# A change to a kernel

A Trainium2 kernel in Tile for eight cores. Each change is traced through the code before it is run; then its result is given, and at the end why.

## The inputs

From the reference program:

~~~python
D_MODEL = 1024
BATCH = 1
SEQ = 512
DEPTH = 1
GRID_W = 64
CTX_LEN = 256
EPS = 1e-6
NEG_INF = -1e30
NA_HEADS = 8
NA_HEAD_DIM = 64
NA_WIDTH = NA_HEADS * NA_HEAD_DIM
NA_WIN_ROWS = 8
NA_WIN_COLS = 16
ROPE_THETA = 10000.0
LRU_WIDTH = D_MODEL
LRU_BLOCKS = 8
LRU_BLOCK = LRU_WIDTH // LRU_BLOCKS
LRU_CONV = 4
LRU_C = 8.0
N_GROUPS = 4
EXPERTS_PER_GROUP = 8
N_EXPERTS = N_GROUPS * EXPERTS_PER_GROUP
TOP_K = 2
D_EXPERT = 512
MOE_BLOCK = 256
K_OFF = 0
V_OFF = K_OFF + NA_WIDTH
LX_OFF = V_OFF + NA_WIDTH
CTX_COLS = LX_OFF + LRU_WIDTH
Q_OFF = CTX_COLS
LG_OFF = Q_OFF + NA_WIDTH
GA_OFF = LG_OFF + LRU_WIDTH
GB_OFF = GA_OFF + D_MODEL
PROJ_COLS = GB_OFF + D_MODEL
kernel_name = 'hybrid_natten_rglru_hmoe_dit_block'
~~~

The reference program's inputs, by name, type and shape, before any split over the cores:

~~~text
x: bfloat16 [1, 512, 1024]
c: bfloat16 [1, 1024]
ctx: bfloat16 [1, 256, 1024]
c_ctx: bfloat16 [1024]
w_mod: bfloat16 [1, 1024, 6144]
b_mod: bfloat16 [1, 6144]
g_mix: bfloat16 [1, 1024]
g_ffn: bfloat16 [1, 1024]
w_in: bfloat16 [1, 1024, 5632]
rpb: bfloat16 [1, 8, 15, 31]
conv_w: bfloat16 [1, 4, 1024]
conv_b: bfloat16 [1, 1024]
lru_wa: bfloat16 [1, 2, 8, 128, 128]
lru_ba: bfloat16 [1, 2, 1024]
lru_wx: bfloat16 [1, 2, 8, 128, 128]
lru_bx: bfloat16 [1, 2, 1024]
lru_lambda: bfloat16 [1, 2, 1024]
w_up_attn: bfloat16 [1, 512, 1024]
w_up_lru: bfloat16 [1, 1024, 1024]
w_out: bfloat16 [1, 1024, 1024]
router_group_w: bfloat16 [1, 1024, 4]
router_group_b: bfloat16 [1, 4]
router_expert_w: bfloat16 [1, 1024, 32]
router_expert_b: bfloat16 [1, 32]
expert_w_gate: bfloat16 [1, 32, 1024, 512]
expert_w_up: bfloat16 [1, 32, 1024, 512]
expert_w_down: bfloat16 [1, 32, 512, 1024]
g_final: bfloat16 [1024]
~~~

## The kernel

This version passes the check below.

~~~python
from contextlib import ExitStack
import ml_dtypes
import numpy as np
from concourse import mybir
import concourse.bass as bass
from concourse.kernels.custom_comms.mesh import (
    tile_mesh_allgather_device,
    tile_mesh_alltoall_device,
)
BF = mybir.dt.bfloat16
F32 = mybir.dt.float32
F16 = mybir.dt.float16
I32 = mybir.dt.int32
ALU = mybir.AluOpType
ACT = mybir.ActivationFunctionType
AX = mybir.AxisListType
GROUPS = [list(range(8))]
EPS = 1e-6
C = 64
SHARE = {}
for _names in (
    ("xt", "gates", "erz"), ("wmod", "gx"), ("hT", "xs"),
    ("av", "w1_2"), ("a2", "w3_2"), ("ix", "ye"), ("mm", "w2_2"), ("uu", "w2_3"),
    ("wo0", "w1_3"), ("wo1", "w3_3"), ("early", "w2_1"), ("ea", "eh"), ("el", "part"), ("w3_0", "of"),
    ("junk0", "lg", "junk2"), ("junk1", "g2", "xo"), ("wKQ", "hs", "gxh", "xnT", "ye2"), ("wLX", "ysrc"), ("pe", "ez1"), ("gatei", "tg"), ("pT", "x2f", "xf"),
    ("wLG", "yT"), ("wGA", "x1h"), ("wGB", "tmpf"), ("wua", "hid"), ("gg", "wrf"), ("cs", "x2"),
    ("t12", "wul"), ("dg", "wrh"), ("bm", "wrg"), ("krot", "xh"), ("qrot", "zs"), ("mask", "wrl"), ("xlp", "olru"),
):
    for _n in _names:
        SHARE[_n] = _names[0]
def input_shard_spec():
    ax = ("core_a", "core_b", "hbm")
    return {
        "rpb": (None, ax, None, None),
        "conv_w": (None, None, ax),
        "conv_b": (None, ax),
        "lru_wa": (None, None, ax, None, None),
        "lru_wx": (None, None, ax, None, None),
        "lru_ba": (None, None, ax),
        "lru_bx": (None, None, ax),
        "lru_lambda": (None, None, ax),
        "w_up_attn": (None, None, ax),
        "w_up_lru": (None, None, ax),
    }
def _tables():
    t = np.arange(512)
    row, col = t % 8, t // 8
    inv = 10000.0 ** (-np.arange(16, dtype=np.float32) / 16)
    cs = np.zeros((128, 2, 512), np.float32)
    for part, scl in ((0, 1.0), (64, 0.125)):
        for half, pos in enumerate((row, col)):
            ang = inv[:, None].astype(np.float32) * pos[None, :].astype(np.float32)
            for s in range(2):
                o = part + half * 32 + s * 16
                cs[o:o + 16, 0] = np.cos(ang) * scl
                cs[o:o + 16, 1] = np.sin(ang) * (-scl if s == 0 else scl)
    cs = cs.reshape(128, 1024).astype(np.float16)
    mask = np.zeros((128, 3, 32, 8), np.float32)
    cl = 15 - np.arange(128) // 8
    for v, (i, base) in enumerate(((0, 0), (1, 8), (3, 32))):
        cq = 16 * i + cl
        st = np.clip(cq - 8, 0, 48)
        cp = base + np.arange(32)
        ok = (cp[None] >= st[:, None]) & (cp[None] < st[:, None] + 16)
        mask[:, v] = np.where(ok, 0.0, -1e30)[:, :, None]
    mask = mask.reshape(128, 768).astype(ml_dtypes.bfloat16)
    ident = np.eye(128, dtype=np.float32)
    tri = (np.arange(128)[:, None] < np.arange(128)[None, :]).astype(np.float32)
    swap = np.zeros((128, 128), np.float32)
    swap[np.arange(128), np.arange(128) ^ 16] = 1.0
    iota = np.tile(np.arange(1, 5 * C + 1, dtype=np.float32), (128, 1))
    off = np.tile(np.arange(4, dtype=np.float32) * C, (128, 4))
    iota = np.concatenate([iota, off + 1, 3 * C - off], 1)
    c16 = np.concatenate([ident, tri, np.ones((128, 128), np.float32), swap, iota], 1).astype(np.float16)
    return cs, mask, c16
def kernel(tc, ins, outs):
    nc = tc.nc
    pid = nc.partition_id()
    tile_t = pid // 2
    half = pid % 2
    cs_np, mask_np, c16_np = _tables()
    out = outs[0]
    V, A, P, T, S = nc.vector, nc.scalar, nc.gpsimd, nc.tensor, nc.sync
    def behind(ins_, *events):
        for ev in events:
            tc.add_manual_dep(ins_.ins, ev.ins.name, mybir.DependencyInfo(mybir.DependencyClass.Sync, mybir.DependencyReason.DATA), reason="pace")
        return ins_
    with ExitStack() as stack:
        sb = stack.enter_context(tc.sbuf_pool(name="sb", bufs=1))
        pp = stack.enter_context(tc.psum_pool(name="ps", bufs=8))
        dr = stack.enter_context(tc.tile_pool(name="dr", bufs=1, space=bass.MemoryType.DRAM))
        stack.enter_context(tc.manual_schedule())
        G8 = GROUPS
        cur = {}
        def open_block(outs_):
            if cur:
                cur["cm"].__exit__(None, None, None)
                cur.clear()
            if outs_:
                cur["cm"] = tc.collective(replica_groups=G8, shared_outs=outs_, sems=len(outs_))
                cur["cc"] = cur["cm"].__enter__()
                cur["n"] = 0
        def send(dst, src, **kw):
            cc = cur["cc"]
            sem = cc.sems[cur["n"]]
            cur["n"] += 1
            inc = cc.remote_dma_broadcast_einops(dst, src, remote_sem=sem, **kw)
            cc.wait_inc(sem, inc, acquire=[dst])
        def gather_(dst, src):
            send(dst, src, repeat="R p c -> S p R c")
        def a2a_(dst, src):
            send(dst, src, rearrange="R P S F -> S P R F")
        def t_(name, shape, dt):
            return sb.tile(shape, dt, name=name, tag=SHARE.get(name, name))
        def ps_(shape, dt=F32):
            return pp.tile(shape, dt, name="ps", tag="ps")
        PACE = [5.0]
        chain = []
        gate = []
        def ld(out_, in_, cost=0.8):
            d = S.dma_start(out=out_, in_=in_)
            if gate:
                behind(d, gate.pop())
            total = 0.0
            for prev, c_ in reversed(chain):
                total += c_
                if total > PACE[0]:
                    behind(d, prev)
                    break
            chain.append((d, cost))
            return d
        nhalf = t_("nhalf", [128, 8], F32)
        V.memset(nhalf[:], -0.5)
        onesf = t_("onesf", [1, 128], F32)
        V.memset(onesf[:], 1.0)
        warm = t_("warm", [128, 1], F32)
        A.activation(warm[:], nhalf[:, 0:1], ACT.Tanh)
        cT = t_("cT", [128, 8, 2], BF)
        ld(cT[:, :, 0], ins["c"][0].rearrange("(k p) -> p k", p=128), 0.45)
        ld(cT[:, :, 1], ins["c_ctx"].rearrange("(k p) -> p k", p=128), 0.45)
        lam = t_("lam", [128, 2], BF)
        ld(lam[:], ins["lru_lambda"][0].rearrange("d p -> p d"), 0.11)
        wmod = t_("wmod", [128, 6144], BF)
        wm1 = wmod[:, 0:2048].rearrange("p (k f) -> p k f", k=8)
        wm2 = wmod[:, 2048:6144].rearrange("p (k f) -> p k f", k=8)
        xt = t_("xt", [128, 6, 1024], BF)
        ld(xt[:, 0], ins["x"][0, 0:128, :])
        ld(wm1, ins["w_mod"][0][:, bass.ds(pid * 256, 256)].rearrange("(k p) f -> p k f", p=128), 1.6)
        b1 = t_("b1", [128, 2], BF)
        ld(b1[:], ins["b_mod"][0][bass.ds(pid * 256, 256)].rearrange("(k p) -> p k", p=128), 0.11)
        c16 = t_("c16", [128, 512 + 5 * C + 32], F16)
        tab16 = nc.inline_tensor(c16_np, name="tab_c16")
        for t in range(1, 4):
            ld(xt[:, t], ins["x"][0, t * 128:(t + 1) * 128, :])
            if t == 1:
                ld(c16[:, 0:128], tab16[:, 0:128], 0.2)
        ident, tri, ones, swap, iota = c16[:, 0:128], c16[:, 128:256], c16[:, 256:384], c16[:, 384:512], c16[:, 512:512 + C]
        iota5, off1, off5 = c16[:, 512:512 + 5 * C], c16[:, 512 + 5 * C:528 + 5 * C], c16[:, 528 + 5 * C:544 + 5 * C]
        gmix = t_("gmix", [128, 8], BF)
        ld(gmix[:], ins["g_mix"][0].rearrange("(k p) -> p k", p=128), 0.45)
        xlp = t_("xlp", [128, 515], F16)
        xcp = t_("xcp", [128, 259], F16)
        P.memset(xlp[:, 0:2], 0.0)
        P.memset(xlp[:, 514:515], 0.0)
        P.memset(xcp[:, 0:2], 0.0)
        P.memset(xcp[:, 258:259], 0.0)
        cf = t_("cf", [128, 16], F32)
        cth = t_("cth", [128, 16], F32)
        chi = t_("chi", [128, 8, 2], F16)
        clo = t_("clo", [128, 8, 2], F16)
        cTf = cT[:].rearrange("p a b -> p (a b)")
        A.activation(cth[:], cTf, ACT.Tanh, scale=0.5)
        V.tensor_scalar(out=cth[:], in0=cth[:], scalar1=0.5, scalar2=0.5, op0=ALU.mult, op1=ALU.add)
        V.tensor_tensor(out=cf[:], in0=cth[:], in1=cTf, op=ALU.mult)
        chf, clf = chi[:].rearrange("p a b -> p (a b)"), clo[:].rearrange("p a b -> p (a b)")
        V.tensor_copy(chf, cf[:])
        V.tensor_sub(clf, cf[:], chf)
        sp_m = t_("sp_m", [128, 2], F32)
        lab = t_("lab", [128, 2], F32)
        m_neg = t_("m_neg", [128, 2], F32)
        V.tensor_scalar(out=sp_m[:], in0=lam[:], scalar1=-1.0, scalar2=0.0, op0=ALU.mult, op1=ALU.max)
        V.scalar_tensor_tensor(out=lab[:], in0=lam[:], scalar=-1.0, in1=lam[:], op0=ALU.mult, op1=ALU.min)
        A.activation(lab[:], lab[:], ACT.Exp)
        A.activation(lab[:], lab[:], ACT.Ln, bias=1.0)
        def modmm(w, nchunk, ncol):
            pm = ps_([128, nchunk, ncol])
            for j in range(nchunk):
                for k in range(8):
                    for s, cc in enumerate((chi, clo)):
                        T.matmul(pm[:, j, :], lhsT=w[:, k, j * 128:(j + 1) * 128], rhs=cc[:, k, 0:ncol],
                                 start=(k == 0 and s == 0), stop=(k == 7 and s == 1))
            return pm
        def fill(n, lhsT=None, rhs=None):
            pf = ps_([128, 512])
            for _ in range(n):
                T.matmul(pf[:], lhsT=ident if lhsT is None else lhsT, rhs=c16[:, 0:512] if rhs is None else rhs, start=True, stop=True)
        pm1 = modmm(wm1, 2, 2)
        fill(6, wmod[:, 0:128], wmod[:, 0:512])
        m1 = t_("m1", [128, 2, 2], F32)
        m1_ = V.tensor_tensor(out=m1[:], in0=pm1[:], in1=b1[:].unsqueeze(2).broadcast_to([128, 2, 2]), op=ALU.add)
        e1 = t_("e1", [128, 8, 4], F32)
        e2 = t_("e2", [128, 8, 4], F32)
        ea = t_("ea", [64, 8, 512], F16)
        el = t_("el", [128, 8, 512], F16)
        open_block([e1[:], e2[:], ea[:], el[:]])
        gather_(e1[:], m1[:].rearrange("p a b -> p (a b)"))
        w_in = ins["w_in"][0]
        def win(dst, off, n):
            ld(dst, w_in[:, bass.ds(pid * n + off, n)].rearrange("(k p) f -> p k f", p=128), 0.73 * n / 64)
        wKQ = t_("wKQ", [128, 8, 128], BF)
        wV = t_("wV", [128, 8, 64], BF)
        wLX = t_("wLX", [128, 8, 128], BF)
        gate.append(m1_)
        for t in range(2):
            ld(xt[:, 4 + t], ins["ctx"][0, t * 128:(t + 1) * 128, :])
        win(wLX[:], 1024, 128)
        ld(c16[:, 128:], tab16[:, 128:], 0.5)
        rd = dr.tile([15, 93], BF, name="rd")
        ld(rd[:].rearrange("a (n c) -> a n c", n=3), ins["rpb"][0, 0].unsqueeze(1).broadcast_to([15, 3, 31]), 0.02)
        cw = t_("cw", [128, 4], BF)
        ld(cw[:], ins["conv_w"][0].rearrange("d p -> p d"), 0.2)
        win(wKQ[:, :, 0:64], 0, 64)
        win(wKQ[:, :, 64:128], 2048, 64)
        cb = t_("cb", [128, 1], BF)
        ld(cb[:], ins["conv_b"][0].rearrange("(p o) -> p o", o=1), 0.1)
        bax = t_("bax", [128, 4], BF)
        ld(bax[:, 0:2], ins["lru_ba"][0].rearrange("d p -> p d"), 0.1)
        ld(bax[:, 2:4], ins["lru_bx"][0].rearrange("d p -> p d"), 0.1)
        wax = t_("wax", [128, 4, 128], BF)
        ld(wax[:, 0:2], ins["lru_wa"][0, :, 0].rearrange("d c o -> c d o"), 0.36)
        ld(wax[:, 2:4], ins["lru_wx"][0, :, 0].rearrange("d c o -> c d o"), 0.36)
        cs = t_("cs", [128, 2, 512], F16)
        ld(cs[:].rearrange("p a b -> p (a b)"), nc.inline_tensor(cs_np, name="tab_cs")[:, :])
        win(wV[:], 512, 64)
        toep = t_("toep", [128, 8, 93], BF)
        rdap = rd[:]
        ld(toep[:].rearrange("p a b -> p (a b)")[:, 0:699], bass.AP(rdap.tensor, rdap.offset + 15, [[1, 16], [93, 8], [1, 699]]), 0.52)
        mask = t_("mask", [128, 3, 32, 8], BF)
        ld(mask[:].rearrange("p a b c -> p (a b c)"), nc.inline_tensor(mask_np, name="tab_mask")[:, :], 0.6)
        ld(wm2, ins["w_mod"][0][:, bass.ds(pid * 512 + 2048, 512)].rearrange("(k p) f -> p k f", p=128), 3.1)
        b2 = t_("b2", [128, 4], BF)
        ld(b2[:], ins["b_mod"][0][bass.ds(pid * 512 + 2048, 512)].rearrange("(k p) -> p k", p=128), 0.2)
        wLG = t_("wLG", [128, 8, 128], BF)
        wGA = t_("wGA", [128, 8, 128], BF)
        wGB = t_("wGB", [128, 8, 128], BF)
        win(wLG[:], 2560, 128)
        win(wGA[:], 3584, 128)
        win(wGB[:], 4608, 128)
        w1, w3, w2 = [None] * 4, [None] * 4, [None] * 4
        def load13(e, parts=range(4)):
            if w1[e] is None:
                w1[e] = t_("w1_%d" % e, [128, 8, 512], BF)
                w3[e] = t_("w3_%d" % e, [128, 8, 512], BF)
            for h in parts:
                for w, nm in ((w1[e], "expert_w_gate"), (w3[e], "expert_w_up")):
                    ld(w[:, 2 * h:2 * h + 2], ins[nm][0, bass.ds(pid + 8 * e, 1), h * 256:(h + 1) * 256].rearrange("o (k p) f -> p (o k) f", p=128))
        def load2(e):
            w2[e] = t_("w2_%d" % e, [128, 4, 1024], BF)
            for h in range(4):
                ld(w2[e][:, h], ins["expert_w_down"][0, bass.ds(pid + 8 * e, 1), h * 128:(h + 1) * 128].rearrange("o p f -> p (o f)"))
        load13(0)
        wos = [t_("wo%d" % n, [128, 4, 1024], BF) for n in range(2)]
        for q in range(4):
            ld(wos[q // 4][:, q % 4], ins["w_out"][0][q * 128:(q + 1) * 128])
        wua = t_("wua", [128, 8, 128], BF)[0:64]
        ld(wua, ins["w_up_attn"][0].rearrange("(k p) f -> p k f", p=64), 0.73)
        gffn = t_("gffn", [128, 8], BF)
        ld(gffn[:], ins["g_ffn"][0].rearrange("(k p) -> p k", p=128), 0.45)
        wr = t_("wr", [128, 8, 36], BF)
        ld(wr[:, :, 0:4], ins["router_group_w"][0].rearrange("(k p) f -> p k f", p=128), 0.45)
        ld(wr[:, :, 4:36], ins["router_expert_w"][0].rearrange("(k p) f -> p k f", p=128), 0.45)
        rb = t_("rb", [1, 36], BF)
        ld(rb[:, 0:4], ins["router_group_b"][:, :], 0.02)
        ld(rb[:, 4:36], ins["router_expert_b"][:, :], 0.02)
        gf = t_("gf", [128, 512], BF)
        ld(gf[:], ins["g_final"][bass.ds(half * 512, 512)].unsqueeze(0).broadcast_to([128, 512]), 0.36)
        ss = t_("ss", [128, 6], F32)
        rstd = t_("rstd", [128, 6], F32)
        msq = t_("msq", [128, 6], F32)
        dg = t_("dg", [128, 6, 128], F16)
        def sq(t, eng):
            junk = t_("junk%d" % eng, [128, 1024], F16)
            if eng == 0:
                A.activation(junk[:], xt[:, t], ACT.Square, accum_out=ss[:, t:t + 1])
            else:
                V.scalar_tensor_tensor(out=junk[:], in0=xt[:, t], scalar=1.0, in1=xt[:, t], op0=ALU.mult, op1=ALU.mult, accum_out=ss[:, t:t + 1])
        def ms_(t, n=1):
            V.tensor_scalar(out=msq[:, t:t + n], in0=ss[:, t:t + n], scalar1=1.0 / 1024, scalar2=EPS, op0=ALU.mult, op1=ALU.add)
            P.tensor_tensor(out=rstd[:, t:t + n], in0=msq[:, t:t + n], in1=nhalf[:, 0:n], op=ALU.pow)
        def dg_(t):
            V.tensor_scalar(out=dg[:, t], in0=ident, scalar1=rstd[:, t:t + 1], scalar2=None, op0=ALU.mult)
        pts = [ps_([128, 8, 64]) for k in range(7)]
        def tr(t, ks):
            for k in ks:
                T.matmul(pts[k][:].rearrange("p r c -> p (r c)")[:, t * 128:(t + 1) * 128], lhsT=xt[:, t, k * 128:(k + 1) * 128], rhs=dg[:, t], start=True, stop=True)
        sq(0, 0)
        ms_(0)
        sq(1, 1)
        dg_(0)
        tr(0, range(7))
        ms_(1)
        sq(2, 0)
        sq(3, 1)
        dg_(1)
        tr(1, range(7))
        pts.append(ps_([128, 8, 64]))
        tr(0, (7,))
        tr(1, (7,))
        ms_(2, 2)
        dg_(2)
        dg_(3)
        for k in range(8):
            tr(2, (k,))
            tr(3, (k,))
        V.tensor_add(sp_m[:], sp_m[:], lab[:])
        V.tensor_scalar(out=m_neg[:], in0=sp_m[:], scalar1=-4.0, scalar2=None, op0=ALU.mult)
        A.activation(warm[:], nhalf[:, 0:1], ACT.Tanh)
        sq(4, 0)
        sq(5, 0)
        early = t_("early", [128, 4096], F16)
        hh = early[:, 0:1536].rearrange("p (d c) -> p d c", d=2)
        xcv, kq, qpl = early[:, 1536:2304], early[:, 2304:2816], early[0:64, 2816:3328]
        diag = early[:, 3328:3840].rearrange("p (j c) -> p j c", j=4)
        hT = t_("hT", [128, 8, 768], F16)
        e1v = e1[:].rearrange("p r (j c) -> p (r j) c", c=2)
        G1 = t_("G1", [128, 8, 2], F32)
        V.scalar_tensor_tensor(out=G1[:], in0=e1v[:, 8:16, :], scalar=1.0, in1=gmix[:].unsqueeze(2).broadcast_to([128, 8, 2]), op0=ALU.add, op1=ALU.mult)
        def evac(n, dst, src, g, b):
            if n % 2 == 0:
                V.tensor_scalar(out=dst, in0=src, scalar1=g, scalar2=b, op0=ALU.mult, op1=ALU.add)
            else:
                A.activation(dst, src, ACT.Identity, scale=g, bias=b)
        pLX = ps_([128, 8, 64])
        def lx(k):
            T.matmul(pLX[:], lhsT=wLX[:, k, :], rhs=hT[:, k, 0:512].rearrange("p (c r) -> p r c", r=8), start=k == 0, stop=k == 7)
        def ctx_tr(k2):
            pc = ps_([128, 2, 2, 128])
            for kk in range(2):
                for t in range(2):
                    T.matmul(pc[:, kk, t], lhsT=xt[:, 4 + t, (2 * k2 + kk) * 128:(2 * k2 + kk + 1) * 128], rhs=dg[:, 4 + t], start=True, stop=True)
            return pc
        def ctx_evac(k2, pc):
            for kk in range(2):
                k = 2 * k2 + kk
                evac(k, hT[:, k, 512:768], pc[:, kk].rearrange("p t c -> p (t c)"), G1[:, k, 1:2], e1v[:, k, 1:2])
        cpcs = []
        for k in range(8):
            evac(0 if k in (0, 1, 3, 5) else 1, hT[:, k, 0:512].rearrange("p (c r) -> p r c", r=8), pts[k][:], G1[:, k, 0:1], e1v[:, k, 0:1])
            if k == 0:
                ms_(4, 2)
            if k == 1:
                dg_(4)
                dg_(5)
            lx(k)
            if k in (3, 5, 6, 7):
                cpcs.append(ctx_tr(len(cpcs)))
        pLX = pLX[:].rearrange("p r c -> p (r c)")
        A.activation(xlp[:, 2:514], pLX, ACT.Copy)
        ctx_evac(0, cpcs[0])
        ctx_evac(1, cpcs[1])
        ctx_evac(2, cpcs[2])
        ctx_evac(3, cpcs[3])
        for j in range(4):
            P.tensor_scalar(out=diag[:, j], in0=ident, scalar1=cw[:, j:j + 1], scalar2=None, op0=ALU.mult)
        baxh = t_("baxh", [128, 4], F32)
        P.tensor_scalar(out=baxh[:], in0=bax[:], scalar1=0.5, scalar2=None, op0=ALU.mult)
        base = (0, 8, 24, 32)
        def proj(w, m, lo, hi, natural=False):
            p_ = ps_([m, 8, 64] if natural else [m, hi - lo])
            for k in range(8):
                rhs = hT[:, k, lo:hi]
                if natural:
                    rhs = rhs.rearrange("p (c r) -> p r c", r=8)
                T.matmul(p_[:], lhsT=w[:, k, :], rhs=rhs, start=k == 0, stop=k == 7)
            return p_[:].rearrange("p r c -> p (r c)") if natural else p_[:]
        gates = t_("gates", [128, 2, 768], F32)
        gatei = t_("gatei", [128, 2, 768], F16)
        def gate_lat(gp):
            dst = (gates, gatei)[gp]
            for d in range(2):
                pg_ = ps_([128, 512])
                T.matmul(pg_[:], lhsT=wax[:, 2 * gp + d], rhs=xcv[:, 0:512], start=True, stop=True)
                A.activation(dst[:, d, 0:512], pg_[:], ACT.Tanh, scale=0.5, bias=baxh[:, 2 * gp + d:2 * gp + d + 1])
        def gate_ctx(gp):
            dst = (gates, gatei)[gp]
            pgc = ps_([128, 2, 256])
            for d in range(2):
                T.matmul(pgc[:, d], lhsT=wax[:, 2 * gp + d], rhs=xcv[:, 512:768], start=True, stop=True)
            for d in range(2):
                A.activation(dst[:, d, 512:768], pgc[:, d], ACT.Tanh, scale=0.5, bias=baxh[:, 2 * gp + d:2 * gp + d + 1])
        pKQ_ = ps_([128, 512])
        pKQ = pKQ_[:]
        def kqmm(ks):
            for k in ks:
                T.matmul(pKQ, lhsT=wKQ[:, k, :], rhs=hT[:, k, 0:512], start=k == 0, stop=k == 7)
        kqmm((0, 1))
        pcv = ps_([128, 512])
        for j in range(4):
            T.matmul(pcv[:], lhsT=diag[:, j], rhs=xlp[:, j:j + 512], start=j == 0, stop=j == 3)
        V.tensor_scalar(out=xcv[:, 0:512], in0=pcv[:], scalar1=cb[:, 0:1], scalar2=None, op0=ALU.add)
        pLXc = proj(wLX, 128, 512, 768)
        A.activation(xcp[:, 2:258], pLXc, ACT.Copy)
        bm = t_("bm", [128, 3, 32, 8], BF)
        for v, w0 in enumerate((16, 8, 0)):
            P.tensor_tensor(out=bm[:, v], in0=toep[:, :, w0:w0 + 32].rearrange("p r c -> p c r"), in1=mask[:, v], op=ALU.add)
        gate_lat(0)
        gate_lat(1)
        pcc = ps_([128, 256])
        for j in range(4):
            T.matmul(pcc[:], lhsT=diag[:, j], rhs=xcp[:, j:j + 256], start=j == 0, stop=j == 3)
        V.tensor_scalar(out=xcv[:, 512:768], in0=pcc[:], scalar1=cb[:, 0:1], scalar2=None, op0=ALU.add)
        kqmm((2, 3, 4))
        gate_ctx(0)
        gate_ctx(1)
        kqmm((5, 6, 7))
        A.activation(kq, pKQ, ACT.Copy)
        P.tensor_scalar(out=qpl[:, ::-1], in0=kq[64:128], scalar1=0.125, scalar2=None, op0=ALU.mult)
        av = t_("av", [128, 2, 768], F32)
        a2 = t_("a2", [128, 2, 768], F32)
        mm = t_("mm", [128, 2, 768], F16)
        ix = t_("ix", [128, 2, 768], F16)
        uu = t_("uu", [128, 2, 768], F16)
        for d in range(2):
            A.activation(av[:, d], gates[:, d], ACT.Exp, scale=m_neg[:, d:d + 1], bias=m_neg[:, d:d + 1])
        def ix_(d):
            V.scalar_tensor_tensor(out=ix[:, d], in0=gatei[:, d], scalar=1.0, in1=xcv, op0=ALU.add, op1=ALU.mult)
        t12 = t_("t12", [128, 2, 512], F16)
        krot = t_("krot", [64, 512], F16)
        qrot = t_("qrot", [64, 512], F16)
        ix_(0)
        V.tensor_tensor(out=t12[:, 0], in0=kq, in1=cs[:, 0], op=ALU.mult)
        pKc = ps_([64, 256])
        for k in range(8):
            T.matmul(pKc[:], lhsT=wKQ[:, k, 0:64], rhs=hT[:, k, 512:768], start=k == 0, stop=k == 7)
        pSW = ps_([128, 512])
        T.matmul(pSW[:], lhsT=swap, rhs=kq, start=True, stop=True)
        V.tensor_tensor(out=t12[:, 1], in0=pSW[:], in1=cs[:, 1], op=ALU.mult)
        V.tensor_tensor(out=a2[:, 0], in0=av[:, 0], in1=av[:, 0], op=ALU.mult)
        P.tensor_tensor(out=a2[:, 1], in0=av[:, 1], in1=av[:, 1], op=ALU.mult)
        V.tensor_tensor(out=krot[:], in0=t12[0:64, 0], in1=t12[0:64, 1], op=ALU.add)
        V.tensor_tensor(out=qrot[:, ::-1], in0=t12[64:128, 0], in1=t12[64:128, 1], op=ALU.add)
        kc = t_("kc", [64, 256], F16)
        V.tensor_copy(kc[:], pKc[:])
        ix_(1)
        pLG = proj(wLG, 128, 0, 512, True)
        for d in range(2):
            A.activation(mm[:, d], a2[:, d], ACT.Sqrt, scale=-1.0, bias=1.0)
        lg = t_("lg", [128, 512], F32)
        A.activation(lg[:], pLG, ACT.Copy, scale=0.5)
        scs = []
        sume = t_("sume", [128, 4], F32)
        nmx = t_("nmx", [128, 4], F32)
        pe = t_("pe", [128, 4, 512], F16)
        pT = t_("pT", [128, 4, 4, 128], F16)
        for i in range(4):
            sc = ps_([128, 512])
            scs.append(sc)
            b8 = base[i] * 8
            T.matmul(sc[:, 256:512], lhsT=qpl[:, 384 - 128 * i:512 - 128 * i], rhs=kc[:], start=True, stop=True)
            T.matmul(sc[:, 0:256], lhsT=qrot[:, 384 - 128 * i:512 - 128 * i], rhs=krot[:, b8:b8 + 256], start=True, stop=False)
            T.matmul(sc[:, 0:256], lhsT=ident, rhs=bm[:, (0, 1, 1, 2)[i]].rearrange("p c r -> p (c r)"), start=False, stop=True)
        def rowmax(i):
            V.tensor_reduce(out=nmx[:, i:i + 1], in_=scs[i][:], axis=AX.X, op=ALU.max, negate=True)
        def uu_(d):
            V.tensor_tensor(out=uu[:, d], in0=mm[:, d], in1=ix[:, d], op=ALU.mult)
        wul = t_("wul", [128, 8, 128], BF)
        ld(wul[:], ins["w_up_lru"][0].rearrange("(k p) f -> p k f", p=128), 1.46)
        g2 = t_("g2", [128, 512], F32)
        rowmax(0)
        rowmax(1)
        uu_(0)
        V.tensor_tensor_scan(hh[:, 0, 512:768], av[:, 0, 512:768], uu[:, 0, 512:768], 0.0, ALU.mult, ALU.add)
        rowmax(2)
        V.tensor_tensor_scan(hh[:, 0, 0:512], av[:, 0, 0:512], uu[:, 0, 0:512], hh[:, 0, 767:768], ALU.mult, ALU.add)
        rowmax(3)
        uu_(1)
        V.tensor_tensor_scan(hh[:, 1, 512:768][:, ::-1], av[:, 1, 512:768][:, ::-1], uu[:, 1, 512:768][:, ::-1], 0.0, ALU.mult, ALU.add)
        V.tensor_tensor_scan(hh[:, 1, 0:512][:, ::-1], av[:, 1, 0:512][:, ::-1], uu[:, 1, 0:512][:, ::-1], hh[:, 1, 512:513], ALU.mult, ALU.add)
        for i in range(4):
            A.activation(pe[:, i], scs[i][:], ACT.Exp, bias=nmx[:, i:i + 1], accum_out=sume[:, i:i + 1])
        P.tensor_tensor(out=g2[:], in0=lg[:], in1=lg[:], op=ALU.mult)
        P.tensor_scalar(out=g2[:], in0=g2[:], scalar1=8 * 0.044715, scalar2=2.0, op0=ALU.mult, op1=ALU.add)
        P.tensor_tensor(out=g2[:], in0=g2[:], in1=lg[:], op=ALU.mult)
        A.activation(g2[:], g2[:], ACT.Tanh, scale=0.7978845608028654)
        vv = t_("vv", [128, 9, 64], F16)
        pV = ps_([128, 7, 64])
        for j in range(7):
            for k in range(8):
                T.matmul(pV[:, j], lhsT=hT[:, k, 64 * j:64 * j + 128], rhs=wV[:, k], start=k == 0, stop=k == 7)
        pVc = ps_([128, 2, 64])
        for j in range(2):
            for k in range(8):
                T.matmul(pVc[:, j], lhsT=hT[:, k, 512 + 128 * j:640 + 128 * j], rhs=wV[:, k], start=k == 0, stop=k == 7)
        A.activation(vv[:, 0:7], pV[:], ACT.Copy)
        A.activation(vv[:, 7:9], pVc[:], ACT.Copy)
        def ptr(i):
            ppt = ps_([128, 4, 128], F16)
            for g in range(4):
                T.transpose(ppt[:, g], pe[:, i, g * 128:(g + 1) * 128], ident)
            return ppt
        for i in range(2):
            A.activation(pT[:, i], ptr(i)[:], ACT.Copy)
        pm2 = modmm(wm2, 4, 1)
        m2 = t_("m2", [128, 4], F32)
        V.tensor_tensor(out=m2[:], in0=pm2[:].rearrange("p a b -> p (a b)"), in1=b2[:], op=ALU.add)
        gather_(e2[:], m2[:])
        ppts = [ptr(2), ptr(3)]
        A.activation(pT[:, 2], ppts[0][:], ACT.Copy)
        tg = t_("tg", [128, 2, 512], F16)
        tm_ = t_("x2f", [128, 2, 512], F32)
        pGA = proj(wGA, 128, 0, 512, True)
        hs = t_("hs", [128, 512], F16)
        V.tensor_tensor(out=hs[:], in0=hh[:, 0, 0:512], in1=hh[:, 1, 0:512], op=ALU.add)
        gg = t_("gg", [128, 512], F16)
        V.scalar_tensor_tensor(out=gg[:], in0=g2[:], scalar=1.0, in1=lg[:], op0=ALU.add, op1=ALU.mult)
        olru = t_("olru", [128, 512], F16)
        V.scalar_tensor_tensor(out=olru[:], in0=hs[:], scalar=0.5, in1=gg[:], op0=ALU.mult, op1=ALU.mult)
        gather_(el[:], olru[:])
        V.tensor_copy(pT[:, 3], ppts[1][:])
        V.reciprocal(sume[:], sume[:])
        po = ps_([128, 4, 64])
        for i in range(4):
            j0 = base[i] // 8
            for g in range(4):
                T.matmul(po[:, i], lhsT=pT[:, i, g], rhs=vv[:, (j0 + 2 * g) if g < 2 else (5 + g)], start=g == 0, stop=g == 3)
        on = t_("on", [128, 4, 64], F16)
        V.tensor_tensor(out=on[:], in0=po[:], in1=sume[:].unsqueeze(2).broadcast_to([128, 4, 64]), op=ALU.mult)
        pGB = proj(wGB, 128, 0, 512, True)
        pot = ps_([64, 4, 128], F16)
        for i in range(4):
            T.transpose(pot[:, i], on[:, i], ident)
        oatt = t_("oatt", [64, 512], F16)
        oatt_ = A.activation(oatt[:].rearrange("p (r i c) -> p i c r", r=8, i=4), pot[:, :, ::-1].rearrange("p i (c r) -> p i c r", c=16), ACT.Copy)
        gather_(ea[:], oatt[:])
        A.activation(tg[:, 0], pGA, ACT.Tanh, scale=0.5)
        A.activation(tg[:, 1], pGB, ACT.Tanh, scale=0.5)
        gate.append(oatt_)
        for q in range(4, 8):
            ld(wos[q // 4][:, q % 4], ins["w_out"][0][q * 128:(q + 1) * 128])
        xo = t_("xo", [128, 1024], BF)
        ld(xo[:], ins["x"][0, bass.ds(tile_t * 128, 128), :])
        load13(1, (0,))
        e2v = e2[:].rearrange("p r j -> p (r j)")
        eb = t_("eb", [128, 12], F32)
        ehi = t_("ehi", [128, 12], F16)
        elo = t_("elo", [128, 12], F16)
        V.tensor_copy(eb[:, 0:8], e2v[:, 0:8])
        V.tensor_copy(eb[:, 8:12], e2v[:, bass.ds(half * 4 + 24, 4)])
        V.tensor_copy(ehi[:], eb[:])
        V.tensor_sub(elo[:], eb[:], ehi[:])
        gx = t_("gx", [128, 512], F32)
        gxh = t_("gxh", [128, 2, 512], F16)
        for n in range(3):
            pr = ps_([128, 512])
            for j in range(4):
                for s, ev in enumerate((ehi, elo)):
                    T.matmul(pr[:, j * 128:(j + 1) * 128], lhsT=ev[:, 4 * n + j:4 * n + j + 1].broadcast_to([128, 128]), rhs=ident, start=s == 0, stop=s == 1)
            A.activation(gxh[:, n] if n < 2 else gx[:], pr[:], ACT.Copy, scale=0.5 if n < 2 else 1.0)
        ga1, ga2h = gxh[:].rearrange("p a b -> p (a b)"), gx[:]
        def gain(r):
            V.tensor_tensor(out=wos[r // 4][:, r % 4], in0=wos[r // 4][:, r % 4], in1=ga1, op=ALU.mult)
        G2 = t_("G2", [128, 8], F32)
        S2 = e2v[:, 8:16]
        V.scalar_tensor_tensor(out=G2[:], in0=e2v[:, 16:24], scalar=1.0, in1=gffn[:], op0=ALU.add, op1=ALU.mult)
        wrf = t_("wrf", [128, 8, 36], F32)
        wrg = t_("wrg", [128, 8, 36], F32)
        wrh = t_("wrh", [128, 8, 36], F16)
        wrl = t_("wrl", [128, 8, 36], F16)
        V.tensor_copy(wrf[:], wr[:])
        V.tensor_tensor(out=wrg[:], in0=wrf[:], in1=G2[:].unsqueeze(2).broadcast_to([128, 8, 36]), op=ALU.mult)
        V.tensor_copy(wrh[:], wrg[:])
        V.tensor_sub(wrl[:], wrg[:], wrh[:])
        pA = ps_([128, 512])
        pB = ps_([128, 512])
        for r in range(8):
            T.matmul(pB[:], lhsT=wul[:, r], rhs=el[:, r], start=r == 0, stop=r == 7)
        gain(0)
        gain(1)
        V.scalar_tensor_tensor(out=tm_[:, 1], in0=tg[:, 1], scalar=1.0, in1=pB[:], op0=ALU.add, op1=ALU.mult)
        gain(2)
        gain(3)
        for hf in range(2):
            for r in range(8):
                T.matmul(pA[:, hf * 256:hf * 256 + 256], lhsT=wua[:, r], rhs=ea[:, r, hf * 256:hf * 256 + 256], start=r == 0, stop=r == 7)
        yT = t_("yT", [128, 8, 128], F16)
        eh = t_("eh", [128, 8, 512], F16)
        eg = t_("eg", [128, 8, 4], F32)
        open_block([yT[:], eh[:], eg[:]])
        ysrc = t_("ysrc", [128, 4, 2, 128], F16)
        tgv = tm_[:].rearrange("p n (t c) -> p n t c", t=4)
        for hf in range(2):
            c2, t2 = slice(hf * 256, hf * 256 + 256), slice(2 * hf, 2 * hf + 2)
            V.scalar_tensor_tensor(out=tm_[:, 0, c2], in0=tg[:, 0, c2], scalar=1.0, in1=pA[:, c2], op0=ALU.add, op1=ALU.mult)
            V.tensor_tensor(out=ysrc[:, t2, 0, :], in0=tgv[:, 0, t2], in1=tgv[:, 1, t2], op=ALU.add)
            A.activation(ysrc[:, t2, 1, :], ysrc[:, t2, 0, :], ACT.Copy)
        pb = ps_([1, 36])
        for k in range(8):
            T.matmul(pb[:], lhsT=S2[:, k:k + 1], rhs=wrf[:, k, :], start=k == 0, stop=k == 7)
        rbias = t_("rbias", [1, 36], F32)
        V.tensor_tensor(out=rbias[:], in0=pb[:], in1=rb[:], op=ALU.add)
        prb = ps_([128, 36])
        T.matmul(prb[:], lhsT=onesf[:], rhs=rbias[:], start=True, stop=True)
        rbb = t_("rbb", [128, 36], F32)
        V.tensor_copy(rbb[:], prb[:])
        fill(4)
        for r in range(4, 8):
            gain(r)
        a2a_(yT[:], ysrc[:].rearrange("p t d c -> p (t d) c"))
        x1h = t_("x1h", [128, 1024], F16)
        ssx = t_("ssx", [128, 4], F32)
        junk2 = t_("junk2", [128, 1024], F16)
        xnT = t_("xnT", [128, 8, 128], F16)
        pxs = []
        for hf in range(2):
            sl = slice(hf * 512, (hf + 1) * 512)
            px = ps_([128, 512])
            pxs.append(px)
            T.matmul(px[:], lhsT=ident, rhs=xo[:, sl], start=True, stop=False)
        for hf in range(2):
            sl = slice(hf * 512, (hf + 1) * 512)
            px = pxs[hf]
            for r in range(8):
                y_ = T.matmul(px[:], lhsT=yT[:, r], rhs=wos[r // 4][:, r % 4, sl], start=False, stop=r == 7)
                if hf == r == 0:
                    gate.append(y_)
                    load2(0)
                    load13(1, (1,))
            V.tensor_copy(x1h[:, sl], px[:])
            A.activation(junk2[:, sl], px[:], ACT.Square, accum_out=ssx[:, hf:hf + 1])
        V.tensor_tensor(out=ssx[:, 2:3], in0=ssx[:, 0:1], in1=ssx[:, 1:2], op=ALU.add)
        V.tensor_scalar(out=ssx[:, 2:3], in0=ssx[:, 2:3], scalar1=1.0 / 1024, scalar2=EPS, op0=ALU.mult, op1=ALU.add)
        P.tensor_tensor(out=ssx[:, 3:4], in0=ssx[:, 2:3], in1=nhalf[:, 0:1], op=ALU.pow)
        rs1 = ssx[:, 3:4]
        xh = t_("xh", [128, 512], F16)
        pxt = ps_([128, 8, 128], F16)
        for k in range(8):
            T.transpose(pxt[:, k], x1h[:, k * 128:(k + 1) * 128], ident)
        A.activation(xnT[:, 4:8], pxt[:, 4:8], ACT.Copy)
        V.tensor_copy(xnT[:, 0:4], pxt[:, 0:4])
        V.tensor_scalar(out=xh[:], in0=x1h[:, bass.ds(half * 512, 512)], scalar1=rs1, scalar2=None, op0=ALU.mult)
        gather_(eh[:], xh[:])
        pl = ps_([128, 36])
        for k in range(8):
            T.matmul(pl[:], lhsT=xnT[:, k], rhs=wrh[:, k], start=k == 0, stop=False)
            T.matmul(pl[:], lhsT=xnT[:, k], rhs=wrl[:, k], start=False, stop=k == 7)
        L = t_("L", [128, 36], F32)
        V.scalar_tensor_tensor(out=L[:], in0=pl[:], scalar=rs1, in1=rbb[:], op0=ALU.mult, op1=ALU.add)
        rt = t_("rt", [128, 8], F32)
        m8 = t_("m8", [128, 8], F32)
        pen = t_("pen", [128, 4], F32)
        ex = t_("ex", [128, 32], F32)
        V.tensor_reduce(out=rt[:, 0:1], in_=L[:, 0:4], axis=AX.X, op=ALU.max, negate=True)
        A.activation(pen[:], L[:, 0:4], ACT.Exp, bias=rt[:, 0:1], accum_out=rt[:, 1:2])
        pen2 = t_("pen2", [128, 4], F32)
        V.tensor_scalar(out=pen2[:], in0=L[:, 0:4], scalar1=rt[:, 0:1], scalar2=0.0, op0=ALU.add, op1=ALU.is_lt)
        Lm = t_("Lm", [128, 4, 8], F32)
        V.scalar_tensor_tensor(out=Lm[:], in0=pen2[:].unsqueeze(2).broadcast_to([128, 4, 8]), scalar=-1e30,
                               in1=L[:, 4:36].rearrange("p (g e) -> p g e", g=4), op0=ALU.mult, op1=ALU.add)
        Lf = Lm[:].rearrange("p g e -> p (g e)")
        V.max(m8[:], Lf)
        V.tensor_scalar(out=rt[:, 2:3], in0=m8[:, 0:1], scalar1=-1.0, scalar2=None, op0=ALU.mult)
        A.activation(ex[:], Lf, ACT.Exp, bias=rt[:, 2:3])
        V.scalar_tensor_tensor(out=ex[:], in0=Lf, scalar=m8[:, 1:2], in1=ex[:], op0=ALU.is_ge, op1=ALU.mult, accum_out=rt[:, 3:4])
        V.tensor_tensor(out=rt[:, 4:5], in0=rt[:, 1:2], in1=rt[:, 3:4], op=ALU.mult)
        V.reciprocal(rt[:, 5:6], rt[:, 4:5])
        gat = t_("gat", [128, 8, 4], F32)
        gat_ = V.tensor_scalar(out=gat[:].rearrange("p j g -> p g j"), in0=ex[:].rearrange("p (g j) -> p g j", g=4), scalar1=rt[:, 5:6], scalar2=None, op0=ALU.mult)
        a2a_(eg[:], gat[:])
        gate.append(gat_)
        load13(1, (2, 3))
        load13(2)
        load2(1)
        load2(2)
        load13(3)
        load2(3)
        fill(14)
        erz = t_("erz", [128, 6160], BF)
        er = erz[:, 0:4096].rearrange("p (q r c) -> p q r c", q=2, r=8)
        ez0 = erz[:, 4096:6160].rearrange("p (r c) -> p r c", r=8)
        ez1 = t_("ez1", [128, 8, 258], BF)
        ezs = [ez0, ez1[:]]
        egv = eg[:].rearrange("p (t d) e -> p t d e", d=2)[:, :, 0, :]
        gh = t_("gh", [128, 4, 4], F16)
        mk = t_("mk", [128, 4, 4], F16)
        V.tensor_scalar(out=mk[:], in0=egv, scalar1=0.0, scalar2=None, op0=ALU.is_gt)
        P.tensor_copy(gh[:], egv)
        prk = ps_([128, 4, 4])
        T.matmul(prk[:], lhsT=tri, rhs=mk[:], start=True, stop=False)
        for t in range(3):
            T.matmul(prk[:, t + 1:4], lhsT=ones, rhs=mk[:, t:t + 1].broadcast_to([128, 3 - t, 4]), start=False, stop=t == 2)
        slots = t_("slots", [128, 2, 16], F32)
        slot = t_("slot", [128, 4], F32)
        prkf, mkf = prk[:].rearrange("p t e -> p (t e)"), mk[:].rearrange("p t e -> p (t e)")
        V.scalar_tensor_tensor(out=slots[:, 0], in0=prkf, scalar=C - 0.5, in1=off5, op0=ALU.is_gt, op1=ALU.mult)
        V.tensor_tensor(out=slots[:, 1], in0=prkf, in1=off1, op=ALU.add)
        V.tensor_tensor(out=slots[:, 0], in0=slots[:, 0], in1=slots[:, 1], op=ALU.add)
        V.tensor_tensor(out=slots[:, 0], in0=slots[:, 0], in1=mkf, op=ALU.mult)
        V.tensor_reduce(out=slot[:], in_=slots[:, 0].rearrange("p (t e) -> p t e", t=4), axis=AX.X, op=ALU.add)
        rk = t_("rk", [128, 16], F16)
        def ranks():
            V.scalar_tensor_tensor(out=rk[:], in0=prk[:].rearrange("p t e -> p (t e)"), scalar=1.0, in1=mk[:].rearrange("p t e -> p (t e)"), op0=ALU.add, op1=ALU.mult)
        pcn = ps_([1, 4])
        for t in range(4):
            T.matmul(pcn[:], lhsT=ones[:, 0:1], rhs=mk[:, t], start=t == 0, stop=t == 3)
        cw_ = t_("cw_", [1, 4], F32)
        cq_ = t_("cq_", [1, 8], F32)
        cnti = t_("cnti", [1, 2], I32)
        def count():
            V.tensor_reduce(out=cq_[:, 0:1], in_=pcn[:], axis=AX.X, op=ALU.max)
            V.tensor_scalar(out=cw_[:], in0=pcn[:], scalar1=C + 0.5, scalar2=None, op0=ALU.is_gt)
            V.tensor_reduce(out=cq_[:, 1:2], in_=cw_[:], axis=AX.X, op=ALU.add)
            V.tensor_tensor(out=cw_[:], in0=cw_[:], in1=iota[0:1, 0:4], op=ALU.mult)
            V.tensor_reduce(out=cq_[:, 2:3], in_=cw_[:], axis=AX.X, op=ALU.add)
            V.tensor_scalar(out=cq_[:, 3:4], in0=cq_[:, 0:1], scalar1=2 * C + 0.5, scalar2=10.0, op0=ALU.is_gt, op1=ALU.mult)
            V.tensor_scalar(out=cq_[:, 4:5], in0=cq_[:, 1:2], scalar1=1.5, scalar2=10.0, op0=ALU.is_gt, op1=ALU.mult)
            V.scalar_tensor_tensor(out=cq_[:, 5:6], in0=cq_[:, 3:4], scalar=cq_[:, 4:5], in1=cq_[:, 2:3], op0=ALU.add, op1=ALU.add)
            V.tensor_scalar(out=cq_[:, 5:6], in0=cq_[:, 5:6], scalar1=5.0, scalar2=None, op0=ALU.min)
            V.tensor_copy(cnti[:, 0:1], cq_[:, 5:6])
            V.tensor_copy(cnti[:, 1:2], cq_[:, 0:1])
        part = t_("part", [128, 2, 8, 256], BF)
        open_block([er[:, 0], er[:, 1], ez0, ez1[:]])
        ehv = eh[:].rearrange("p (t h) c -> p t (h c)", h=2)
        xs = t_("xs", [128, 6144], F16)
        sel = xs[:, 0:1280].rearrange("p (t s) -> p t s", t=4)
        sT = xs[:, 1280:2304].rearrange("p (j c) -> p j c", j=2)
        xg5 = xs[:, 2304:4864].rearrange("p (k w s) -> p k w s", k=8, w=5)
        sT2 = xs[:, 4864:5376]
        P.memset(sT2[C:128], 0.0)
        hid2 = xs[:, 5376:5888].rearrange("p (c s) -> p c s", c=4)
        gs = t_("gs", [C, 5], F32)
        hid = t_("hid", [128, 2, 4, C], F16)
        tmp = t_("tmpf", [128, 2, 4, C], F32)
        ye = t_("ye", [128, 2, 1024], F16)
        xf = t_("xf", [128, 1024], F32)
        tmp2 = xf[:, 0:512].rearrange("p (c s) -> p c s", c=4)
        ye2 = t_("ye2", [128, 1024], F16)
        P.memset(ye2[C:128], 0.0)
        ghs = t_("ghs", [128, 4], F16)
        def dispatch(rk_, after_sel=None, between=None):
            extra = after_sel is not None
            for t in range(4):
                if extra:
                    V.tensor_scalar(out=sel[:, t], in0=iota5, scalar1=slot[:, t:t + 1], scalar2=None, op0=ALU.is_equal)
                else:
                    V.tensor_tensor(out=sel[:, t, 0:4 * C].rearrange("p (e c) -> p e c", e=4), in0=iota.unsqueeze(1).broadcast_to([128, 4, C]),
                                    in1=rk_[:, 4 * t:4 * t + 4].unsqueeze(2).broadcast_to([128, 4, C]), op=ALU.is_equal)
            if extra:
                ranks()
            if extra:
                fill(3)
            psts = [ps_([128, 512], F16) for _ in range(2)]
            for t in range(4):
                for j in range(2):
                    T.transpose(psts[j][:, t * 128:(t + 1) * 128], sel[:, t, j * 128:(j + 1) * 128], ident)
            V.tensor_copy(sT[:, 0], psts[0][:])
            A.activation(sT[:, 1], psts[1][:], ACT.Copy)
            pgs = ps_([C, 5])
            for e_ in range(5 if extra else 4):
                for t in range(4):
                    T.matmul(pgs[:, e_:e_ + 1], lhsT=sel[:, t, e_ * C:(e_ + 1) * C], rhs=gh[:, t, e_:e_ + 1] if e_ < 4 else ghs[:, t:t + 1], start=t == 0, stop=t == 3)
            if extra:
                pst = ps_([C, 512], F16)
                for t in range(4):
                    T.transpose(pst[:, t * 128:(t + 1) * 128], sel[:, t, 4 * C:5 * C], ident)
                A.activation(sT2[0:C], pst[:], ACT.Copy)
            nw = 5 if extra else 4
            V.tensor_scalar(out=gs[:, 0:nw], in0=pgs[:, 0:nw], scalar1=0.5, scalar2=None, op0=ALU.mult)
            if extra:
                after_sel()
            for k in range(8):
                if k == 4 and between:
                    between()
                pg = ps_([128, nw * C])
                for t in range(4):
                    T.matmul(pg[:], lhsT=ehv[:, t, k * 128:(k + 1) * 128], rhs=sel[:, t, 0:nw * C], start=t == 0, stop=t == 3)
                evac(k, xg5[:, k, 0:nw].rearrange("p w s -> p (w s)"), pg[:], G2[:, k:k + 1], S2[:, k:k + 1])
        def up(e, n, wide=False):
            if wide:
                pps = [ps_([128, 4, 2, C]) for _ in range(2)]
                pa_, pb_ = pps[0][:].rearrange("p c w s -> p c (w s)"), pps[1][:].rearrange("p c w s -> p c (w s)")
                tm, hd = tmp2, hid2
            else:
                pp13 = ps_([128, 2, 4, C])
                pa_, pb_ = pp13[:, 0], pp13[:, 1]
                tm, hd = tmp[:, n % 2], hid[:, n % 2]
            for m, w in enumerate((w1, w3)):
                for c in range(4):
                    for k in range(8):
                        if wide:
                            T.matmul(pps[m][:, c], lhsT=w[e][:, k, c * 128:(c + 1) * 128], rhs=xg5[:, k, e::4 - e], start=k == 0, stop=k == 7)
                        else:
                            T.matmul(pp13[:, m, c], lhsT=w[e][:, k, c * 128:(c + 1) * 128], rhs=xg5[:, k, e], start=k == 0, stop=k == 7)
            A.activation(tm, pa_, ACT.Tanh, scale=0.5)
            V.scalar_tensor_tensor(out=tm, in0=tm, scalar=1.0, in1=pa_, op0=ALU.add, op1=ALU.mult)
            V.tensor_tensor(out=hd, in0=tm, in1=pb_, op=ALU.mult)
        def down(e, n, wide=False):
            hd = hid2 if wide else hid[:, n % 2]
            p0 = (e % 2) * C
            for hf in range(2):
                sl = slice(hf * 512, (hf + 1) * 512)
                py = ps_([2 * C if wide else C, 512])
                for c in range(4):
                    T.matmul(py[:], lhsT=hd[:, c], rhs=w2[e][:, c, sl], start=c == 0, stop=c == 3)
                if hf == 0 or wide:
                    A.activation(ye[p0:p0 + C, e // 2, sl], py[0:C], ACT.Copy, scale=gs[:, e:e + 1])
                else:
                    V.tensor_scalar(out=ye[p0:p0 + C, e // 2, sl], in0=py[0:C], scalar1=gs[:, e:e + 1], scalar2=None, op0=ALU.mult)
                if wide:
                    V.tensor_scalar(out=ye2[0:C, sl], in0=py[C:2 * C], scalar1=gs[:, 4:5], scalar2=None, op0=ALU.mult)
        def scatter(first, wide=False):
            for q in range(2):
                for t in range(4):
                    po_ = ps_([128, 2, 256])
                    for hf in range(2):
                        c0 = hf * 512 + q * 256
                        for j in range(2):
                            T.matmul(po_[:, hf], lhsT=sT[:, j, t * 128:(t + 1) * 128], rhs=ye[:, j, c0:c0 + 256], start=j == 0, stop=j == 1 and not wide)
                        if wide:
                            T.matmul(po_[:, hf], lhsT=sT2[:, t * 128:(t + 1) * 128], rhs=ye2[:, c0:c0 + 256], start=False, stop=True)
                    dst = part[:, q, 2 * t:2 * t + 2]
                    if not first:
                        V.tensor_tensor(out=dst, in0=po_[:], in1=dst, op=ALU.add)
                    elif t % 2 == 0:
                        V.tensor_copy(dst, po_[:])
                    else:
                        A.activation(dst, po_[:], ACT.Copy)
        def experts(order, wide=None, first=True):
            up(order[0], 0)
            for n in range(1, 4):
                up(order[n], n, order[n] == wide)
                down(order[n - 1], n - 1)
            down(order[3], 3, order[3] == wide)
            scatter(first, wide is not None)
        arm = []
        def choose():
            arm.append(nc.values_load(cnti[0:1, 0:1], min_val=0, max_val=5))
        with nc.allow_low_precision("at most one term is not zero"):
            V.tensor_reduce(out=ghs[:], in_=gh[:], axis=AX.X, op=ALU.add)
        dispatch(rk[:], count, choose)
        for a_ in tc.Switch(arm[0], 6):
            if a_ < 5:
                order = [e for e in range(4) if e != a_ - 1] + [a_ - 1] * (a_ > 0)
                experts(order, a_ - 1 if a_ else None)
            else:
                most = nc.values_load(cnti[0:1, 1:2], min_val=0, max_val=512)
                rks = t_("rks", [128, 16], F16)
                V.tensor_scalar(out=rks[:], in0=rk[:], scalar1=float(C), scalar2=None, op0=ALU.add)
                V.memset(part[:], 0.0)
                with tc.For_i(0, (most + (C - 1)) // C, 1):
                    V.tensor_scalar(out=rks[:], in0=rks[:], scalar1=-float(C), scalar2=None, op0=ALU.add)
                    dispatch(rks[:])
                    experts(range(4), None, False)
        x2 = t_("x2", [128, 512], F32)
        zs = t_("zs", [128, 2, 258], BF)
        ssz = t_("ssz", [128, 2], F32)
        for q in range(2):
            a2a_(er[:, q], part[:, q])
        for q in range(2):
            sl = slice(q * 256, (q + 1) * 256)
            pz = ps_([128, 256])
            for r in range(8):
                T.matmul(pz[:], lhsT=ident, rhs=er[:, q, r], start=r == 0, stop=r == 7)
            V.tensor_tensor(out=x2[:, sl], in0=ga2h[:, sl], in1=pz[:], op=ALU.mult)
            V.tensor_tensor(out=x2[:, sl], in0=x1h[:, bass.ds(half * 512 + q * 256, 256)], in1=x2[:, sl], op=ALU.add)
            A.activation(junk2[:, sl], x2[:, sl], ACT.Square, accum_out=ssz[:, q:q + 1])
            V.tensor_tensor(out=zs[:, q, 0:256], in0=x2[:, sl], in1=gf[:, sl], op=ALU.mult)
            V.tensor_copy(zs[:, q, 256:257], ssz[:, q:q + 1])
            V.tensor_sub(zs[:, q, 257:258], ssz[:, q:q + 1], zs[:, q, 256:257])
            gather_(ezs[q], zs[:, q])
        open_block([])
        sz = t_("sz", [128, 2, 8], F32)
        for q in range(2):
            V.tensor_tensor(out=sz[:, q], in0=ezs[q][:, :, 256], in1=ezs[q][:, :, 257], op=ALU.add)
        rf = t_("rf", [128, 4], F32)
        V.tensor_reduce(out=rf[:], in_=sz[:].rearrange("p q (t h) -> p t q h", h=2), axis=AX.XY, op=ALU.add)
        V.tensor_scalar(out=rf[:], in0=rf[:], scalar1=1.0 / 1024, scalar2=EPS, op0=ALU.mult, op1=ALU.add)
        rf2 = t_("rf2", [128, 4], F32)
        of = t_("of", [128, 4, 2, 2, 256], BF)
        P.tensor_tensor(out=rf2[:], in0=rf[:], in1=nhalf[:, 0:4], op=ALU.pow)
        for t in range(4):
            for q in range(2):
                src, dst = ezs[q][:, 2 * t:2 * t + 2, 0:256], of[:, t, :, q]
                if t == 3:
                    A.activation(dst, src, ACT.Copy, scale=rf2[:, t:t + 1])
                else:
                    V.tensor_scalar(out=dst, in0=src, scalar1=rf2[:, t:t + 1], scalar2=None, op0=ALU.mult)
            S.dma_start(out=out[0, t * 128:(t + 1) * 128, :], in_=of[:, t].rearrange("p a b c -> p (a b c)"))
~~~

## The check

Each version is built for the chip and then run in the instruction-level simulator with its race detector on. The run must end, and the outputs must be finite and agree with the reference within bounds. A version can fail by a data race, a semaphore race, a deadlock, NaN or inf, wrong values, a read of memory that it has not written, or a refusal by the build. The simulator fills memory that was never written with NaN and refuses most reads of bytes that still belong to an earlier tile. Tile gives a tile its slot at its first write; tiles of one tag take their slots in the order in which the code first writes them, while other ready work may be reordered; a deadlock over slots is found when the kernel is built.

## Change 1, to the kernel above

~~~diff
--- before.py
+++ after.py
@@ -852,27 +852,37 @@
                     experts(range(4), None, False)
         x2 = t_("x2", [128, 512], F32)
         zs = t_("zs", [128, 2, 258], BF)
-        ssz = t_("ssz", [128, 2], F32)
         for q in range(2):
             a2a_(er[:, q], part[:, q])
+        zsum = [zs[:, q, 256:258].bitcast(F32) for q in range(2)]
+        esum = [ezs[q][:, :, 256:258].bitcast(F32) for q in range(2)]
+        sls = [slice(q * 256, (q + 1) * 256) for q in range(2)]
+        pzs = []
         for q in range(2):
-            sl = slice(q * 256, (q + 1) * 256)
             pz = ps_([128, 256])
+            pzs.append(pz)
             for r in range(8):
                 T.matmul(pz[:], lhsT=ident, rhs=er[:, q, r], start=r == 0, stop=r == 7)
-            V.tensor_tensor(out=x2[:, sl], in0=ga2h[:, sl], in1=pz[:], op=ALU.mult)
-            V.tensor_tensor(out=x2[:, sl], in0=x1h[:, bass.ds(half * 512 + q * 256, 256)], in1=x2[:, sl], op=ALU.add)
-            A.activation(junk2[:, sl], x2[:, sl], ACT.Square, accum_out=ssz[:, q:q + 1])
-            V.tensor_tensor(out=zs[:, q, 0:256], in0=x2[:, sl], in1=gf[:, sl], op=ALU.mult)
-            V.tensor_copy(zs[:, q, 256:257], ssz[:, q:q + 1])
-            V.tensor_sub(zs[:, q, 257:258], ssz[:, q:q + 1], zs[:, q, 256:257])
+        def gated(q):
+            V.tensor_tensor(out=x2[:, sls[q]], in0=ga2h[:, sls[q]], in1=pzs[q][:], op=ALU.mult)
+        def resid(q):
+            V.tensor_tensor(out=x2[:, sls[q]], in0=x1h[:, bass.ds(half * 512 + q * 256, 256)], in1=x2[:, sls[q]], op=ALU.add)
+            A.activation(junk2[:, sls[q]], x2[:, sls[q]], ACT.Square, accum_out=zsum[q])
+        def scaled(q):
+            V.tensor_tensor(out=zs[:, q, 0:256], in0=x2[:, sls[q]], in1=gf[:, sls[q]], op=ALU.mult)
             gather_(ezs[q], zs[:, q])
+        gated(0)
+        resid(0)
+        gated(1)
+        scaled(0)
+        resid(1)
+        scaled(1)
         open_block([])
-        sz = t_("sz", [128, 2, 8], F32)
+        rfq = t_("rfq", [128, 2, 4], F32)
+        rf = t_("rf", [128, 4], F32)
         for q in range(2):
-            V.tensor_tensor(out=sz[:, q], in0=ezs[q][:, :, 256], in1=ezs[q][:, :, 257], op=ALU.add)
-        rf = t_("rf", [128, 4], F32)
-        V.tensor_reduce(out=rf[:], in_=sz[:].rearrange("p q (t h) -> p t q h", h=2), axis=AX.XY, op=ALU.add)
+            V.tensor_tensor(out=rfq[:, q], in0=esum[q][:, 0::2, 0], in1=esum[q][:, 1::2, 0], op=ALU.add)
+        V.tensor_tensor(out=rf[:], in0=rfq[:, 0], in1=rfq[:, 1], op=ALU.add)
         V.tensor_scalar(out=rf[:], in0=rf[:], scalar1=1.0 / 1024, scalar2=EPS, op0=ALU.mult, op1=ALU.add)
         rf2 = t_("rf2", [128, 4], F32)
         of = t_("of", [128, 4, 2, 2, 256], BF)
~~~

### Trace

1. Hunks, in order.
   - `ssz` goes. `zsum[q]` views the last two bf16 of `zs[:, q]` as one F32, and `esum[q]` does the same for each rank's row of `ezs[q]`.
   - The q loop splits: both `pz` groups are written first and held in `pzs`. Then come `gated`, `resid` and `scaled`, in the order g0, r0, g1, s0, r1, s1.
   - The `accum_out` of Square moves from `ssz` to `zsum[q]`. The two DVE ops that made a high and low bf16 pair go.
   - After `open_block([])`, `sz` and its XY reduce go. `rfq` [128,2,4] F32 and three-operand adds take their place. `rf` keeps its shape.

2. Are the F32 views aligned and whole? `zs` is [128,2,258] BF, so a row is 1032 bytes. `zs[:, q, 256:258]` starts at byte 512 for q=0 and at 516+512 = 1028 for q=1. Both are multiples of 4, and two bf16 make one F32, so `zsum[q]` is [128,1].
   For `ez0`, `erz[:, 4096:6160]` starts at byte 8192. Rank r's pair is at 8192+516r+512: 8704 for r=0, 10768 for r=4, 12316 for r=7, all multiples of 4. The `erz` row is 12320 bytes, so the last pair ends exactly at its end.
   For `ez1` the pairs lie at 512+516r, from 512 to 4124, ending at 4128 = 8·516. Strides of 258 bf16 become 129 F32, a whole number. The Trainium skill's SBUF page asks that an operand start at a multiple of its element size; with padded tile starts that holds.

3. Who writes the payload? The first write to `zs` is now Square's accumulator in `resid(0)`, covering bytes 512 to 515. `scaled(0)` then writes bytes 0 to 511. For q=1 the ranges are 1028 to 1031 and 516 to 1027. Together they fill all 258 columns of each q before `gather_(ezs[q], zs[:, q])`. No byte is left unwritten.
   The tile's slot is shared with `qrot` under one tag. `qrot` is last read by the score matmuls, long before, and no third tile of the tag follows. Making the views earlier writes nothing.

4. Is the gather ordered behind both writers? It reads `zs[:, q]`, written by ScalarE (sum) and VectorE (256 values). In the earlier form all of `zs` came from VectorE, so a ScalarE edge is newly needed. Dependencies come from the tile's access history, and the view is taken from `zs` itself, so the read of columns 256 and 257 overlaps the recorded write. How the view's recording works inside the builder is not printed. The printed code gives no second buffer that could escape it.
   `resid(1)` writes bytes 1028 to 1031 while gather 0 may still read 0 to 515. These are disjoint.

5. Does the reorder create a cycle across cores? Sends remain er0, er1, ez0, ez1, against four sems and four shared outs, so `cur["n"]` still runs 0, 1, 2, 3. Both a2a sends precede all later work in the code and take their source from `part`.
   PE runs 8 matmuls for q=0, then 8 for q=1. The second group waits for er1 from every core. VectorE runs `gated(0)`, the add of `resid(0)`, then `gated(1)`, which waits for pz of q=1, then the multiply of `scaled(0)`, whose output gather 0 reads. So gather 0 now stands behind the arrival of er1. Does er1 on any core wait for a gather? No: `a2a_(er[:, q], part[:, q])` is traced for both q before any `gather_`. The chain is er0, er1, ez0, ez1 on every core, without a back edge.

6. PSUM: two `pz` tiles are live together under tag `ps`, which has 8 buffers. Each [128,256] F32 is 1024 bytes padded to its own bank. The q=1 matmuls may run while `gated(0)` reads, but in another bank, so no collision. Each group starts with `start=r == 0` and its bank holds no other open group. `gated(q)` takes only one PSUM input, the other being `gx` in SBUF.

7. In-queue hazards. `gated(0)` writes `x2[:, 0:256]`, which the add of `resid(0)` reads and rewrites next on VectorE, as a tracked dependency. Square and `scaled(0)` both only read that slice. `gated(1)` and `resid(1)` touch columns 256 to 511, which are disjoint. `junk2` halves are separate too. The removed `tensor_copy` and `tensor_sub` carried VectorE's wait for ScalarE's sum. After removal, the only consumer of the sum is the gather, checked in step 4.

8. Does the arithmetic of the tail agree? `esum[q]` is [128,8,1]. `[:, 0::2, 0]` picks ranks 0, 2, 4, 6 and `[:, 1::2, 0]` picks 1, 3, 5, 7, each [128,4], into `rfq[:, q]`. For t=0 that is ranks 0 and 1, for t=2 ranks 4 and 5, for t=3 ranks 6 and 7. This matches the old split `(t h)` with h=2. Adding `rfq[:, 0]` and `rfq[:, 1]` gives the sum over q. The F32 travels whole, where previously it went as two bf16 parts, so precision does not fall. All inputs start at partition 0 and are F32.

9. Are the bytes changed in transit? Source and destination are both bf16, so no cast is asked and the DMA moves bits. The second bf16 holds the low half of an F32 (or the first does; the order is the same at both ends). Such a half can have all exponent bits set and look like a bf16 NaN. Does anything compute on it as bf16? The output loop reads `ezs[q][:, 2 * t:2 * t + 2, 0:256]`, which stops before column 256, and the sums read only the F32 view. So no engine interprets it. Whether the simulator's finiteness check looks at DMA payloads by dtype is not shown; this stays an open risk.

10. Are remote writes awaited before the new reads? `send` calls `cc.wait_inc(sem, inc, acquire=[dst])` with dst `ezs[q]`, and `open_block([])` closes the block before `rfq` is written. The views lie wholly inside the acquired range.
    Space: `ssz` (8 bytes) and `sz` (64) go and `rfq` (32) comes, so there is no growth. Each new name is defined before use.

11. Weighing: no certain fault was found. The riskiest new access is the F32 sum carried in bf16 columns 256 and 257. It is closed for values by the matching `esum` view and the slice `0:256`. The remainder is the unseen handling of the view and of NaN-like halves in a copy. The forecast is that the version should pass.

Verdict before the run: it passes the check (chance of passing: 80 in 100).

### Result

The version produced NaN or inf.

~~~text
concourse.bass_interp.WorkerFailure: Worker process crashed during simulation: 1 (exit code 1), 2 (exit code 1), 3 (exit code 1), 4 (exit code 1), 5 (exit code 1), 6 (exit code 1), 7 (exit code 1)
Worker 1 raised bass_rust.NonfiniteError: zs_3632 has 1 nan elements, 0.0030281007751937986%
(The other workers' errors are in this exception's `raised`, and on stderr.)
~~~

## Trying a fix

Step 9 left this risk open. 0.0030281 percent is 1 in 33024 = 128 · 258, one `zs[:, q]` slice: one half of an F32 sum, likely column 256, reads as a BF NaN in `gather_(ezs[q], zs[:, q])`. The send must name source and destination as F32.

~~~diff
--- before.py
+++ after.py
@@ -680,4 +680,5 @@
         ez1 = t_("ez1", [128, 8, 258], BF)
         ezs = [ez0, ez1[:]]
+        ezw = [ez_.bitcast(F32) for ez_ in ezs]
         egv = eg[:].rearrange("p (t d) e -> p t d e", d=2)[:, :, 0, :]
         gh = t_("gh", [128, 4, 4], F16)
@@ -719,5 +720,5 @@
             V.tensor_copy(cnti[:, 1:2], cq_[:, 0:1])
         part = t_("part", [128, 2, 8, 256], BF)
-        open_block([er[:, 0], er[:, 1], ez0, ez1[:]])
+        open_block([er[:, 0], er[:, 1], ezw[0], ezw[1]])
         ehv = eh[:].rearrange("p (t h) c -> p t (h c)", h=2)
         xs = t_("xs", [128, 6144], F16)
@@ -871,5 +872,5 @@
         def scaled(q):
             V.tensor_tensor(out=zs[:, q, 0:256], in0=x2[:, sls[q]], in1=gf[:, sls[q]], op=ALU.mult)
-            gather_(ezs[q], zs[:, q])
+            gather_(ezw[q], zs[:, q].bitcast(F32))
         gated(0)
         resid(0)
~~~

Each row becomes 129 F32 words. The last is the sum at its own dtype; the others pair two finite BF values, whose upper half sets the exponent, so they stay finite. A real NaN in `x2` still reaches the sum. Bytes, counts and the four shared outs are unchanged. The remaining risk is that a bitcast view is refused as a shared destination or loses its link to the tile's history; declaring and sending the same views limits it. Chance of passing: 80 in 100.

The patched version passed the check.

The run confirms that the message is gone with the F32 views; the patched version was not run on a chip. The patch only quiets the check: the program moves the same bytes as before, and no order is added. "must name source and destination as F32" is too strong: an integer view carries the same bits. Given up is the test of each even column of `0:256` under BF. The `open_block` hunk and the `ezw` destinations were not tested alone.

## Why change 1 failed

The runs support the rule that decides the case: an element in the source of a gather like this one (`repeat=`) that is not finite under the source's float dtype ends the run, even if nothing computes on it. Before the change each sum travelled as a bf16 value and its bf16 remainder, both finite, which protected these lines. The patch moves the same bits, and no printed line computes on the pair as bf16: `esum` reads it as F32.

On a chip. Only the checker objects to this; by the code and the pages no harm to the result on a chip follows (not run).

The trace in hindsight. Step 9 is where the forecast failed. It found that such a half can "look like a bf16 NaN", then asked only whether "anything compute[s] on it as bf16" and left the finiteness check as "an open risk". Step 11 then called the access "closed for values" and forecast a pass, which holds only if the source of a send is not tested under its dtype. The list of failures has "NaN or inf" without limiting it to values that an engine computes with.

The step also never counted how often the pattern occurs. For evenly spread low bits the chance is about 1/256 per sum, so the 128 sums of one gather give about 0.5 bad elements. With 16 gathers over eight cores a failure is almost sure once a send's source is tested. A forecast of 80 gives that open question too little weight. The patched version passed with the F32 sum still carried in those columns, so the fault lay in the dtype under which the send named them.

The alignment, send order and rank pairing in steps 2, 5 and 8 hold on recount.

To carry over. When a change packs bits of another dtype into columns of a tile with a float dtype, as F32 bits into a bf16 tile here, check every later access that names those columns under the tile's dtype, copies and sends included, and estimate how often an element reads as NaN or inf.
